# A change to a kernel

A Trainium2 kernel in raw Bass. Each change is traced through the code before it is run; then its result is given, and at the end why.

## The inputs

From the reference program:

~~~python
D_MODEL = 1024
BATCH = 1
SEQ = 256
DEPTH = 1
DEC_BATCH = 1
DEC_SEQ = 1024
PAST_LEN = 128
SSD_D_INNER = 1024
SSD_HEAD_DIM = 64
SSD_N_HEADS = SSD_D_INNER // SSD_HEAD_DIM
SSD_N_GROUPS = 2
SSD_D_STATE = 64
SSD_CONV = 5
SSD_CHUNK = 128
SSD_CONV_DIM = SSD_D_INNER + 2 * SSD_N_GROUPS * SSD_D_STATE
ATTN_HEADS = 8
ATTN_HEAD_DIM = 64
ATTN_V_DIM = 2 * ATTN_HEAD_DIM
ATTN_QK_WIDTH = ATTN_HEADS * 2 * ATTN_HEAD_DIM
ATTN_V_WIDTH = ATTN_HEADS * ATTN_V_DIM
Q_BLOCK = 128
REL_BUCKETS = 32
REL_MAX_DIST = 128
PEER_N_KEYS = 128
PEER_N_EXPERTS = PEER_N_KEYS * PEER_N_KEYS
PEER_HEADS = 8
PEER_D_KEY = 128
PEER_TOPK = 16
PEER_TOKEN_BLOCK = 128
IN_WIDTH = SSD_D_INNER + SSD_CONV_DIM + 2 * SSD_N_HEADS + 2 * ATTN_QK_WIDTH + ATTN_V_WIDTH + 2 * D_MODEL
EPS = 1e-6
kernel_name = "hybrid_ssd_diffattn_peer_encoder"
~~~

The reference program's inputs, by name, type and shape:

~~~text
x_prompt: float32 [1, 256, 1024]
x_sample: float32 [1, 1024, 1024]
rel_bias: float32 [32, 8]
norm1_gain: float32 [1, 1024]
w_in: float32 [1, 1024, 7456]
conv_w: float32 [1, 5, 1, 1280]
conv_b: float32 [1, 1280]
dt_bias_f: float32 [1, 16]
dt_bias_b: float32 [1, 16]
a_log_f: float32 [1, 16]
a_log_b: float32 [1, 16]
d_skip: float32 [1, 16]
ssd_norm_gain: float32 [1, 1024]
w_ssd_proj: float32 [1, 1024, 1024]
q_norm_gain: float32 [1, 64]
k_norm_gain: float32 [1, 64]
lambda_q1: float32 [1, 64]
lambda_k1: float32 [1, 64]
lambda_q2: float32 [1, 64]
lambda_k2: float32 [1, 64]
subln_gain: float32 [1, 128]
w_attn_proj: float32 [1, 1024, 1024]
w_out: float32 [1, 1024, 1024]
norm2_gain: float32 [1, 1024]
peer_w_q: float32 [1, 1024, 1024]
peer_sub_keys: float32 [1, 2, 128, 64]
peer_u: float32 [1, 16384, 1024]
peer_v: float32 [1, 16384, 1024]
~~~

## The kernel

This version passes the check below. Parts that the changes do not touch are left out, as marked.

~~~python
import math
from contextlib import ExitStack
import concourse.bass as bass
from concourse import mybir
F32 = mybir.dt.float32
U32 = mybir.dt.uint32
ALU = mybir.AluOpType
ACT = mybir.ActivationFunctionType
AX = mybir.AxisListType
P = 128
D = 1024
DC = D // P
PROMPT, SAMPLE = 256, 1024
T = PROMPT + SAMPLE
TB = T // P
SEQS = ((0, PROMPT), (PROMPT, SAMPLE))
SPANS = ((0, 512), (512, 512), (1024, 256))
EPS = 1e-6
SSD_HEADS, SSD_HD, STATE = 16, 64, 64
HEADS, HD = 8, 64
CONV = 5
CONV_TILES = 10
ROW_Z, ROW_XBC, ROW_Q, ROW_K, ROW_GS, ROW_GA = 0, 1024, 2304, 3328, 4352, 5376
PROJ_TILES = 50
KEYS, TOPK, PHEADS = 128, 16, 8
# ... lines 26 to 32 left out
    def __init__(self, eng, sem, base=0):
        self.eng, self.sem, self.n = eng, sem, base
    def step(self, ins):
        ins.then_inc(self.sem, 1)
        self.n += 1
    def settle(self):
        self.eng.wait_ge(self.sem, self.n)
    def link(self, ins):
        self.step(ins)
        self.settle()
# ... lines 43 to 56 left out
    c.ident = ctx.enter_context(nc.sbuf_tensor("ident", [P, P], F32))
    c.ones = ctx.enter_context(nc.sbuf_tensor("ones", [P, P], F32))
# ... lines 59 to 72 left out
def project(nc, c, x, gain1, w_feat, w_v, w_dt, feat, v_tok, dt_tok):
    with ExitStack() as ctx:
        sb = lambda n, s, d=F32: ctx.enter_context(nc.sbuf_tensor(n, s, d))
        sem = c.semaphore
        FR = mybir.dt.float32r
        PASSES = ((0, 0), (0, 1), (1, 0))
        x_in = [sb(f"x_in{b}", [P, D]) for b in range(2)]
# ... lines 80 to 91 left out
        turned = [ctx.enter_context(nc.psum_tensor(f"turned{b}", [P, 4, P], F32)) for b in range(2)]
# ... lines 93 to 95 left out
        sq_done, rt_done, rc_done = sem("p_sq_done"), sem("p_rt_done"), sem("p_rc_done")
        ms_done, x_scaled, x_turned = sem("p_ms_done"), sem("p_x_scaled"), sem("p_x_turned")
# ... lines 98 to 104 left out
        stored = [c.software_semaphore(f"p_stored{b}") for b in range(2)]
# ... lines 106 to 111 left out
        with nc.Block() as block:
# ... lines 113 to 194 left out
            def _(dve):
# ... lines 196 to 203 left out
                def x_part_lo(n):
                    at = (slice(None), slice(4, 8), slice(n * P, (n + 1) * P))
# ... lines 206 to 238 left out
            def _(pe):
                def tile_part(s, b, half):
                    t0, tn = SPANS[s]
# ... lines 242 to 293 left out
            def _(pool):
# ... lines 295 to 297 left out
                def x_part_lo(n):
                    at = (slice(None), slice(0, 4), slice(n * P, (n + 1) * P))
# ... lines 300 to 310 left out
                def store(n, b, i):
                    pool.wait_ge(evacuated[b], i + 1)
                    pool.dma_start(feat[bass.ds(n * P, P), :], out[b][:]).then_inc(stored[b], 16)
# ... lines 314 to 335 left out
def ssd(nc, c, feat, dt_tok, conv_w, conv_b, vec32, d_col, gain, yn_feat):
    QUADS, C4 = 4, 4 * SSD_HD
    EB = 4
    PADW = 2 * (CONV - 1) + T
    CONVW = PADW - (CONV - 1)
    CONV_AT = ((0, 0, PROMPT), (PROMPT + 4, PROMPT, SAMPLE))
    steps = []
    for t0, n in SEQS:
        lo, hi = t0 // P, (t0 + n) // P
# ... lines 345 to 364 stand in the diff
        dec = sb("dec", [P, TB, 16])
        xpad = [sb(f"xpad{j}", [P, PADW]) for j in range(2)]
        cacc = [sb(f"cacc{j}", [P, CONVW]) for j in range(2)]
        bT, cT = sb("bT", [P, T]), sb("cT", [P, T])
# ... lines 369 to 381 stand in the diff
        y_all = sb("y_all", [P, 8, T])
        seg = [[ps(f"seg{b}{d}", [P, 4, P]) for d in range(2)] for b in range(2)]
        pcs = [ps(f"pcs{b}", [P, 4, P]) for b in range(2)]
# ... lines 385 to 403 stand in the diff
        ncs_f = ncs.rearrange("p d c h -> p d (c h)")
        wst_f = wst.rearrange("p d c h -> p d (c h)")
        row_b = ROW_XBC + D
        with nc.Block() as block:
            @block.sync
            def _(sp):
                sp.dma_start(cw[:], conv_w).then_inc(small_in, 16)
                sp.dma_start(cb[:], conv_b).then_inc(small_in, 16)
                sp.dma_start(dcol[:], d_col).then_inc(small_in, 16)
                sp.dma_start(gcol[:], gain).then_inc(small_in, 16)
                sp.dma_start(v32[:], vec32.unsqueeze(0).broadcast_to([P, 2, 32])).then_inc(small_in, 16)
                with nc.allow_non_contiguous_dma(reason="32 step sizes of a token"):
                    sp.dma_start(dt[:], dt_tok.rearrange("(c p) n -> p c n", p=P)).then_inc(small_in, 16)
                sp.wait_ge(masks, 1)
                for j in range(2):
# ... lines 419 to 438 stand in the diff
                sp.wait_ge(out_stored, 8 * 16)
            @block.gpsimd
# ... lines 441 to 447 stand in the diff
                    out=out[:], in_=in_[:], compare_op=op, fill=fill, base=0, pattern=[[l, P]], channel_multiplier=k)
                sel(upto, c.ones, ALU.is_ge, 0.0, 1, -1)
                sel(since, c.ones, ALU.is_ge, 0.0, -1, 1)
                sel(after, c.ones, ALU.is_gt, 0.0, -1, 1)
                sel(before, c.ones, ALU.is_gt, 0.0, 1, -1)
# ... lines 453 to 481 stand in the diff
                act.wait_ge(dve_a, 2)
                for j, dst in enumerate((bT, cT)):
                    for at, t0, n in CONV_AT:
                        ins = nc.scalar.activation(dst[:, t0:t0 + n], cacc[j][:, at:at + n], ACT.Silu,
                                                   bias=cb[:, 8 + j:9 + j])
                    ins.then_inc(act_a, 1)
                act.wait_ge(dve_a, 3)
                nc.scalar.activation(tmp[1][:], tmp[0][:], ACT.Abs).then_inc(act_a, 1)
                act.wait_ge(act_a, 3)
                nc.scalar.activation(tmp[1][:], tmp[1][:], ACT.Exp, scale=-1.0).then_inc(act_a, 1)
# ... lines 492 to 497 stand in the diff
                for d in range(2):
                    ins = nc.scalar.activation(dec[64 * d:64 * d + 64].rearrange("p c h -> p (c h)"),
                                               pcs[d].rearrange("p a b -> p (a b)")[64 * d:64 * d + 64, 0:160], ACT.Exp)
                ins.then_inc(act_a, 1)
# ... lines 502 to 552 stand in the diff
                pe.wait_ge(act_a, 1)
                for ch in range(TB):
                    if ch >= 2:
                        pe.wait_ge(dve_a, 5 + ch - 1)
                    nc.tensor.transpose(py[ch % 2][:, 0:P], bT[:, ch * P:(ch + 1) * P], c.ident[:]).then_inc(pe_a, 1)
                pe.wait_ge(dve_a, 5 + TB)
                for bank, m, d in ((seg[0][0], upto, 0), (seg[0][1], since, 1), (seg[1][0], after, 0),
                                   (seg[1][1], before, 1), (pcs[0], c.ones, 0), (pcs[1], c.ones, 1)):
                    nc.tensor.matmul(bank.rearrange("p a b -> p (a b)")[:, 0:160], m[:],
                                     a[:, :, 16 * d:16 * d + 16], start=True, stop=True).then_inc(pe_a, 1)
                pe.wait_ge(act_a, 2)
                for k in range(2 * TB):
# ... lines 565 to 626 stand in the diff
            def _(dve):
                pa = Chain(dve, dve_a)
                dve.wait_ge(small_in, 96)
                dve.wait_ge(bc_in, 64)
                dq = Chain(dve, dve_q)
                def conv(j, tile, chain, done):
                    for k in range(CONV):
                        src, wk = xpad[j][:, k:k + CONVW], cw[:, tile, k:k + 1]
                        if k == 0:
                            ins = nc.vector.tensor_scalar(cacc[j][:], src, wk, None, ALU.mult)
                        else:
                            ins = nc.vector.scalar_tensor_tensor(out=cacc[j][:], in0=src, scalar=wk, in1=cacc[j][:],
                                                                 op0=ALU.mult, op1=ALU.add)
                        if k < CONV - 1:
# ... lines 641 to 648 stand in the diff
                        dve.wait_ge(conv_step, 2 * (CONV - 1) * q + ((CONV - 1) * j + k))
                        ins = nc.vector.scalar_tensor_tensor(out=cacc[j][:], in0=src, scalar=wk, in1=cacc[j][:],
                                                             op0=ALU.mult, op1=ALU.add)
                    ins.then_inc(conv_step if k < CONV - 1 else conv_done, 1)
                for j in range(2):
                    conv(j, 8 + j, dq.link, pa.step)
                tf = [t[:] for t in tmp]
                nc.vector.tensor_tensor(tf[0], dt[:], v32[:, 0:1, :].broadcast_to([P, TB, 32]), ALU.add).then_inc(dve_a, 1)
                dve.wait_ge(act_a, 4)
                nc.vector.tensor_scalar(tf[2], tf[1], 1.0, None, ALU.add).then_inc(dve_a, 1)
                dve.wait_ge(act_a, 6)
# ... lines 660 to 663 left out
                dq.link(nc.vector.tensor_tensor(tf[3], tf[3], dt[:], ALU.add))
                dq.link(nc.vector.reciprocal(tf[2], tf[2]))
                dq.link(nc.vector.tensor_tensor(tf[3], tf[3], tf[2], ALU.mult))
                dq.link(nc.vector.tensor_tensor(tf[3], tf[3], tf[1], ALU.mult))
# ... lines 668 to 780 stand in the diff
                                                       in1=cacc[g][:, 0:T], op0=ALU.mult, op1=ALU.mult).then_inc(norm_done, 1)
def attention(nc, c, feat, v_tok, rel_bias, bucket_hot, q_gain, k_gain, lam_vecs, sub_gain, o_feat):
    LEFT = SAMPLE - P
    STRIP = LEFT + SAMPLE
    RT = 2 * SAMPLE
    blocks = []
    groups = []
    for t0, n in SEQS:
# ... lines 789 to 802 left out
    EB = 5
    LAG = 3
    POOLED = 640
    assert NB % EB == 0 and NG == 3
    with ExitStack() as ctx:
        sb = lambda n, s, d=F32: ctx.enter_context(nc.sbuf_tensor(n, s, d))
        ps = lambda n, s: ctx.enter_context(nc.psum_tensor(n, s, F32))
        sem = c.semaphore
# ... lines 811 to 815 left out
        ROWS = 32 * len(SPANS)
        half_one = sb("half_one", [P, 2 * ROWS - 2])
        col_one = sb("col_one", [P, 2 * ROWS - 1])
        FR = mybir.dt.float32r
# ... lines 820 to 846 left out
        sums = tr[0].rearrange("p a b -> p (a b)")[0:ROWS, :]
# ... lines 848 to 854 left out
        root_in, root_done, rinv_done = sem("a_root_in"), sem("a_root_done"), sem("a_rinv_done")
# ... lines 856 to 859 left out
        nmx_done, exp_done, dve_q = sem("a_nmx_done"), sem("a_exp_done"), sem("a_dve_q")
# ... lines 861 to 867 left out
        with nc.Block() as block:
# ... lines 869 to 945 left out
            def _(act):
# ... lines 947 to 970 left out
                def keep_output(g, h):
                    q0, qn = groups[g][0], groups[g][1]
# ... lines 973 to 1232 left out
def mix(nc, c, feat, yn_feat, o_feat, w_ssd, w_attn, w_out, wo, mixed):
    FR = mybir.dt.float32r
# ... lines 1235 to 1237 left out
        sb = lambda n, s, d=F32: ctx.enter_context(nc.sbuf_tensor(n, s, d))
        sem = c.semaphore
        src = [sb(f"mx_src{j}", [P, DC, T], FR) for j in range(2)]
# ... lines 1241 to 1376 left out
        sb = lambda n, s, d=F32: ctx.enter_context(nc.sbuf_tensor(n, s, d))
        ps = lambda n, s: ctx.enter_context(nc.psum_tensor(n, s, F32))
        sem = c.semaphore
# ... lines 1380 to 1411 left out
        x_in = [sem(f"r_x_in{b}") for b in range(2)]
        h_stored = [sem(f"r_h_stored{b}") for b in range(2)]
        hn_stored = [sem(f"r_hn_stored{b}") for b in range(2)]
        h_sum, h_done, sq_done, rt_done, rc_done = (sem(f"r_{n}") for n in ("h_sum", "h_done", "sq_done", "rt_done", "rc_done"))
# ... lines 1416 to 1418 left out
        dve_q, dve_f, pos_done, gate_done = (sem(f"r_{n}") for n in ("dve_q", "dve_f", "pos_done", "gate_done"))
        marked, folded, pick_done = ([sem(f"r_{n}{j}") for j in range(2)] for n in ("marked", "folded", "pick_done"))
        shift_done, exp_done, turned, kept, stored = (sem(f"r_{n}") for n in ("shift_done", "exp_done", "turned", "kept", "stored"))
# ... lines 1422 to 1514 left out
                def keep_turned(n):
                    act.wait_ge(turned, n + 1)
                    nc.scalar.activation(out[:, :, n * P:(n + 1) * P], turn_ps[:, 0:3, :], ACT.Copy).then_inc(kept, 1)
# ... lines 1518 to 1651 left out
                    def step(ins):
                        ins.then_inc(dve_q, 1)
                        links[0] += 1
                    def settle():
                        dve.wait_ge(dve_q, n * PER + links[0])
                        beat()
# ... lines 1658 to 1748 left out
        sb = lambda n, s, d=F32: ctx.enter_context(nc.sbuf_tensor(n, s, d))
        sem = c.semaphore
# ... lines 1751 to 1898 left out
    bank = lambda t, odd: (RT * odd + ring(t)) % ORING
    assert 2 * RT % ORING == 0 and RB % GB == 0 and TURN % 2 == 0
    with ExitStack() as ctx:
        sb = lambda n, s, d=F32: ctx.enter_context(nc.sbuf_tensor(n, s, d))
        ps = lambda n, s: ctx.enter_context(nc.psum_tensor(n, s, F32))
        sem = c.semaphore
# ... lines 1905 to 1912 left out
        row = [sb(f"e_row{m}", [P, D]) for m in range(RB)]
# ... lines 1914 to 1921 left out
        x_in = [sem(f"e_x_in{k}") for k in range(DC)]
# ... lines 1923 to 1961 left out
                def ahead(p, first=False, more=True):
                    sp.wait_ge(u_lo, 2 * p + 2)
                    load_u(2 * p + 3, 1)
                    if not first:
                        sp.wait_ge(v_lo, 2 * p + 1)
                        load_v(2 * p + 1)
                    sp.wait_ge(v_lo, 2 * p + 2)
                    load_v(2 * p + 2)
                    sp.wait_ge(wt_done, NQ * p + 3)
                    load_g(2 * p + 2, 0)
                    if more:
                        sp.wait_ge(u_lo, 2 * p + 3)
                        load_u(2 * p + 4, 0)
                    sp.wait_ge(wt_done, NQ * p + 4)
                    load_g(2 * p + 3, 1)
# ... lines 1977 to 2194 left out
                    def outputs(back, *tiles):
                        for t in tiles:
                            if back and not first:
                                add_output(p - 1, t, 1 - odd, second)
                            elif not back and not last:
                                add_output(p, t, odd, first)
# ... lines 2201 to 2277 left out
    feat = scratch("feat_dram", (PROJ_TILES * P, T))
# ... lines 2279 to 2365 left out
~~~

## The check

Each version is built for the chip and then run in the instruction-level simulator with its race detector on. The run must end, and the outputs must be finite and agree with the reference within bounds. A version can fail by a data race, a semaphore race, a deadlock, NaN or inf, wrong values, a read of memory that it has not written, or a refusal by the build. The simulator fills memory that was never written with NaN and refuses most reads of bytes that still belong to an earlier tile.

## Change 1, to the kernel above

~~~diff
--- before.py
+++ after.py
@@ -345,20 +345,26 @@
         steps += [(lo + j, hi - 1 - j) for j in range(hi - lo - 1)]
     NS = len(steps)
     EARLY = (2, 5)
+    TURN_ORDER = [0, 1]
+    for j in range(4):
+        TURN_ORDER += [2 + j, TB - 1 - j]
+    LAST = QUADS * TB
+    SILU_AT = 3
+    TURNS_AT = {4 + j: (2 * j, 2 * j + 1) for j in range(TB // 2)}
+    TAPS_AT = {4: (0,), 5: (1,), 6: (2,), 7: (3,), 8: (4,), 9: (5,), 10: (6,), 11: (7, 8), 12: (9,)}
+    STEPS_AT = {5: (0,), 6: (1,), 7: (2,), 8: (3,), 9: (4, 5), 10: (6,), 11: (7,)}
+    def ahead(table, n):
+        q, at = divmod(n, TB)
+        return [(q + 1, i) for i in table.get(at, ())] + [(q, i) for i in table.get(at + TB, ()) if q]
     with ExitStack() as ctx:
         sb = lambda n, s, d=F32: ctx.enter_context(nc.sbuf_tensor(n, s, d))
         ps = lambda n, s: ctx.enter_context(nc.psum_tensor(n, s, F32))
         sem = c.semaphore
         upto, since = sb("upto", [P, P]), sb("since", [P, P])
-        after, before = sb("after", [P, P]), sb("before", [P, P])
         neg = [sb(f"neg{d}", [P, P]) for d in range(2)]
-        zero = sb("zero", [P, P])
         cw, cb = sb("cw", [P, CONV_TILES, CONV]), sb("cb", [P, CONV_TILES])
         dcol, gcol = sb("dcol", [P, 8]), sb("gcol", [P, 8])
-        v32 = sb("v32", [P, 2, 32])
         dt = sb("dt", [P, TB, 32])
-        tmp = [sb(f"sp{j}", [P, TB, 32]) for j in range(4)]
-        acol = sb("acol", [P, 32])
         a = sb("a", [P, TB, 32])
         ncs = sb("ncs", [P, 2, TB, 16])
         wst = sb("wst", [P, 2, TB, 16])
@@ -369,13 +375,16 @@
         b_tok = sb("b_tok", [P, TB, P])
         cdup = sb("cdup", [P, 2, T])
         cbT = sb("cbT", [P, 2, TB, P])
-        xT = [sb(f"xT{j}", [P, T]) for j in range(2)]
-        zT = [sb(f"zT{j}", [P, T]) for j in range(2)]
-        x_tok = sb("x_tok", [P, TB, C4])
-        a_st = sb("a_st", [P, 2, TB, 4])
-        b_st = sb("b_st", [P, TB, STATE])
+        xT = [[sb(f"xT{j}", [P, T]) for j in range(2)], [bT, cT]]
+        zT = [[sb(f"zT{b}{j}", [P, T]) for j in range(2)] for b in range(2)]
+        x_tok = [sb(f"x_tok{b}", [P, TB, C4]) for b in range(2)]
         xw = [[sb(f"xw{j}{d}", [P, C4]) for d in range(2)] for j in range(2)]
-        prev = sb("prev", [P, TB, C4])
+        after, before, zero = (t[:, 0:P] for t in (xw[0][0], xw[0][1], xw[1][0]))
+        spare = x_tok[1].rearrange("p a b -> p (a b)")
+        tmp = [spare[:, 320 * j:320 * (j + 1)].rearrange("p (a b) -> p a b", b=32) for j in range(4)]
+        acol = spare[:, 1280:1312]
+        v32 = spare[:, 1312:1376].rearrange("p (a b) -> p a b", b=32)
+        prev = [sb(f"prev{b}", [P, TB, C4]) for b in range(2)]
         scan_t = sb("scan_t", [P, C4])
         e = [[sb(f"e{b}{d}", [P, 4, P]) for d in range(2)] for b in range(EB)]
         ecs = [sb(f"ecs{b}", [P, 4, P]) for b in range(EB)]
@@ -385,19 +394,20 @@
         py = [ps(f"py{b}", [P, 512]) for b in range(2)]
         sg = [seg[0][0], seg[0][1], seg[1][0], seg[1][1]]
         sums = [seg[0], seg[1], pcs]
+        turn_bank = [t.rearrange("p a b -> p (a b)")[:, 0:C4] for t in sg], py[0][:, C4:2 * C4]
+        state_bank = [t[:, 0:C4] for t in py], py[1][:, C4:2 * C4]
         small_in, bc_in = sem("s_small_in"), sem("s_bc_in")
         masks = sem("s_masks")
         dve_a, act_a, pe_a = sem("s_dve_a"), sem("s_act_a"), sem("s_pe_a")
         dup_in = sem("s_dup_in")
-        x_in, z_in = sem("s_x_in"), sem("s_z_in")
+        x_in, z_in = sem("s_x_in"), [sem(f"s_z_in{b}") for b in range(2)]
         quad_done, conv_done, silu_done = sem("s_quad_done"), sem("s_conv_done"), sem("s_silu_done")
         x_turned, x_tok_done = sem("s_x_turned"), sem("s_x_tok_done")
         xw_done, states_done, scanned = sem("s_xw_done"), sem("s_states_done"), sem("s_scanned")
         masked, exp_done = sem("s_masked"), sem("s_exp_done")
         cs_done, ecs_done, ce_done = sem("s_cs_done"), sem("s_ecs_done"), sem("s_ce_done")
-        dt_done, m_done, y_done, y_read = sem("s_dt_done"), sem("s_m_done"), sem("s_y_done"), sem("s_y_read")
+        m_done, y_done, y_read = sem("s_m_done"), sem("s_y_done"), sem("s_y_read")
         conv_step, wst_ready = sem("s_conv_step"), sem("s_wst_ready")
-        quad_set = sem("s_quad_set")
         z_done, dve_q = sem("s_z_done"), sem("s_dve_q")
         sq_done, sum_done, root_done = sem("s_sq_done"), sem("s_sum_done"), sem("s_root_done")
         norm_done, out_stored, sem_recip = sem("s_norm_done"), sem("s_out_stored"), sem("s_recip_done")
@@ -419,20 +429,33 @@
                     for at, t0, n in CONV_AT:
                         sp.dma_start(xpad[j][:, at + 2:at + 2 + n],
                                      feat[row_b + j * P:row_b + (j + 1) * P, t0:t0 + n]).then_inc(bc_in, 16)
+                def load_x(q, j):
+                    for at, t0, n in CONV_AT:
+                        row = ROW_XBC + (2 * q + j) * P
+                        sp.dma_start(xpad[j][:, at + 2:at + 2 + n], feat[row:row + P, t0:t0 + n]).then_inc(x_in, 16)
+                def load_z(q):
+                    for j in range(2):
+                        row = ROW_Z + (2 * q + j) * P
+                        sp.dma_start(zT[q % 2][j][:], feat[row:row + P, :]).then_inc(z_in[q % 2], 16)
+                for j in range(2):
+                    sp.wait_ge(dve_a, j + 1)
+                    load_x(0, j)
                 sp.wait_ge(act_a, 3)
                 for g in range(2):
                     for half in range(2):
                         sp.dma_start(cdup[64 * half:64 * half + 64, g, :], cT[64 * g:64 * g + 64, :]).then_inc(dup_in, 16)
-                sp.wait_ge(dve_a, 2)
-                with sp.Fori(0, QUADS) as q:
-                    sp.wait_ge(conv_done, 2 * q)
+                for j in range(2):
+                    sp.wait_ge(conv_done, j + 1)
+                    load_x(1, j)
+                load_z(0)
+                load_z(1)
+                for q in range(2, QUADS):
                     for j in range(2):
-                        for at, t0, n in CONV_AT:
-                            sp.dma_start(xpad[j][:, at + 2:at + 2 + n],
-                                         feat[bass.ds(ROW_XBC + j * P + q * 2 * P, P), t0:t0 + n]).then_inc(x_in, 16)
-                    sp.wait_ge(quad_done, q)
-                    for j in range(2):
-                        sp.dma_start(zT[j][:], feat[bass.ds(ROW_Z + j * P + q * 2 * P, P), :]).then_inc(z_in, 16)
+                        sp.wait_ge(conv_done, 2 * (q - 1) + j + 1)
+                        load_x(q, j)
+                for q in range(2, QUADS):
+                    sp.wait_ge(quad_done, q - 1)
+                    load_z(q)
                 for k in range(8):
                     sp.wait_ge(norm_done, k + 1)
                     sp.dma_start(yn_feat[k * P:(k + 1) * P, :], y_all[:, k, :]).then_inc(out_stored, 16)
@@ -441,7 +464,8 @@
             def _(pool):
                 for j in range(2):
                     pool.memset(xpad[j][:], 0.0)
-                pool.memset(prev[:], 0.0)
+                for b in range(2):
+                    pool.memset(prev[b][:], 0.0)
                 pool.memset(zero[:], 0.0).then_inc(masks, 1)
                 pool.wait_ge(masks, 1)
                 sel = lambda out, in_, op, fill, l, k: pool.affine_select(
@@ -453,29 +477,26 @@
                 sel(neg[0], zero, ALU.is_ge, -1e30, 1, -1)
                 sel(neg[1], zero, ALU.is_ge, -1e30, -1, 1).then_inc(masks, 1)
                 pool.wait_ge(wst_ready, 1)
-                with pool.Fori(0, QUADS) as q:
-                    pool.wait_ge(x_tok_done, (q + 1) * TB)
-                    for k in range(NS):
-                        if k >= 2:
-                            pool.wait_ge(states_done, q * NS + k - 1)
-                        for d, ch in enumerate(steps[k]):
-                            ins = nc.gpsimd.tensor_tensor(
-                                xw[k % 2][d].rearrange("p (h e) -> p h e", h=4), x_tok[:, ch, :].rearrange("p (h e) -> p h e", h=4),
-                                wst[:, d, ch, bass.ds(4 * q, 4)].unsqueeze(2).broadcast_to([P, 4, 64]), ALU.mult)
-                        ins.then_inc(xw_done, 1)
-                    for ch in range(TB):
-                        b = ch % 2
-                        n = q * TB + ch
-                        pool.wait_ge(ecs_done, n + 1)
-                        nc.gpsimd.tensor_tensor(ecs[ch % EB][:], ecs[ch % EB][:],
-                                                cdup[:, bass.ds(q // 2, 1), ch * P:(ch + 1) * P].broadcast_to([P, 4, P]),
-                                                ALU.mult).then_inc(ce_done, 1)
-                        for d in range(2):
-                            pool.wait_ge(exp_done, 2 * n + d + 1)
-                            ins = nc.gpsimd.tensor_tensor(e[ch % EB][d][:], e[ch % EB][d][:],
-                                                          dt[:, ch, bass.ds(16 * d + 4 * q, 4)].unsqueeze(2).broadcast_to([P, 4, P]),
-                                                          ALU.mult)
-                        ins.then_inc(dt_done, 1)
+                def weigh(q, k):
+                    pool.wait_ge(x_tok_done, q * TB + min(2 * (k + 1), TB))
+                    if q * NS + k >= 2:
+                        pool.wait_ge(states_done, q * NS + k - 1)
+                    for d, ch in enumerate(steps[k]):
+                        ins = nc.gpsimd.tensor_tensor(
+                            xw[k % 2][d].rearrange("p (h e) -> p h e", h=4), x_tok[q % 2][:, ch, :].rearrange("p (h e) -> p h e", h=4),
+                            wst[:, d, ch, 4 * q:4 * q + 4].unsqueeze(2).broadcast_to([P, 4, 64]), ALU.mult)
+                    ins.then_inc(xw_done, 1)
+                for k in range(NS):
+                    weigh(0, k)
+                for n in range(LAST):
+                    q, ch = divmod(n, TB)
+                    pool.wait_ge(ecs_done, n + 1)
+                    nc.gpsimd.tensor_tensor(ecs[n % EB][:], ecs[n % EB][:],
+                                            cdup[:, q // 2:q // 2 + 1, ch * P:(ch + 1) * P].broadcast_to([P, 4, P]),
+                                            ALU.mult).then_inc(ce_done, 1)
+                    for qn, k in ahead(STEPS_AT, n):
+                        if qn < QUADS:
+                            weigh(qn, k)
             @block.scalar
             def _(act):
                 act.wait_ge(small_in, 96)
@@ -492,6 +513,8 @@
                 nc.scalar.activation(acol[:], v32[:, 1, :], ACT.Exp).then_inc(act_a, 1)
                 act.wait_ge(dve_a, 4)
                 nc.scalar.activation(tmp[3][:], tmp[2][:], ACT.Ln).then_inc(act_a, 1)
+                act.wait_ge(dve_a, 5)
+                nc.scalar.activation(tmp[1][:], tmp[2][:], ACT.Ln).then_inc(act_a, 1)
                 act.wait_ge(pe_a, TB + 6)
                 for d in range(2):
                     nc.scalar.activation(wst_f[:, d, :], seg[1][d].rearrange("p a b -> p (a b)")[:, 0:160], ACT.Exp)
@@ -502,51 +525,64 @@
                 for k in range(2 * TB):
                     act.wait_ge(pe_a, TB + 6 + k + 1)
                     nc.scalar.activation(cbT[:, k // TB, k % TB, :], py[k % 2][:, 0:P], ACT.Copy).then_inc(act_a, 1)
-                with act.Fori(0, QUADS) as q:
-                    act.wait_ge(y_read, q * TB)
+                def silu_x(q):
                     for j in range(2):
                         act.wait_ge(conv_done, 2 * q + j + 1)
                         for at, t0, n in CONV_AT:
-                            ins = nc.scalar.activation(xT[j][:, t0:t0 + n], cacc[j][:, at:at + n], ACT.Silu,
-                                                       bias=cb[:, bass.ds(2 * q + j, 1)])
+                            ins = nc.scalar.activation(xT[q % 2][j][:, t0:t0 + n], cacc[j][:, at:at + n], ACT.Silu,
+                                                       bias=cb[:, 2 * q + j:2 * q + j + 1])
                         ins.then_inc(silu_done, 1)
-                    for ch in range(TB):
-                        act.wait_ge(x_turned, q * TB + ch + 1)
-                        nc.scalar.activation(x_tok[:, ch, :], sg[ch % 4].rearrange("p a b -> p (a b)")[:, 0:C4],
-                                             ACT.Copy).then_inc(x_tok_done, 1)
-                    act.wait_ge(z_in, (q + 1) * 32)
+                def silu_z(q):
+                    act.wait_ge(z_in[q % 2], (q // 2 + 1) * 32)
                     for j in range(2):
-                        ins = nc.scalar.activation(zT[j][:], zT[j][:], ACT.Silu)
+                        ins = nc.scalar.activation(zT[q % 2][j][:], zT[q % 2][j][:], ACT.Silu)
                     ins.then_inc(z_done, 1)
-                    def exp_sums(ch):
-                        n = q * TB + ch
-                        act.wait_ge(cs_done, n + 1)
-                        if ch >= EB:
-                            act.wait_ge(y_done, n - EB + 1)
-                        for d in range(2):
-                            r = slice(64 * d, 64 * d + 64)
-                            ins = nc.scalar.activation(ecs[ch % EB][r], sums[ch % 3][d][r], ACT.Exp)
-                        ins.then_inc(ecs_done, 1)
-                    def exp_decays(ch):
-                        act.wait_ge(masked, q * TB + ch + 1)
-                        for d in range(2):
-                            for h in range(4):
-                                ins = nc.scalar.activation(e[ch % EB][d][:, h, :], e[ch % EB][d][:, h, :], ACT.Exp,
-                                                           bias=ncs[:, d, ch, bass.ds(4 * q + h, 1)])
-                            ins.then_inc(exp_done, 1)
-                    for ch in range(TB):
-                        exp_sums(ch)
-                        if ch:
-                            exp_decays(ch - 1)
-                    exp_decays(TB - 1)
+                def keep_turned(q, i):
+                    act.wait_ge(x_turned, q * TB + i + 1)
+                    bank = turn_bank[0][i % 4] if q == 0 else turn_bank[1]
+                    nc.scalar.activation(x_tok[q % 2][:, TURN_ORDER[i], :], bank, ACT.Copy).then_inc(x_tok_done, 1)
+                def exp_sums(n):
+                    act.wait_ge(cs_done, n + 1)
+                    if n >= EB:
+                        act.wait_ge(y_done, n - EB + 1)
+                    for d in range(2):
+                        r = slice(64 * d, 64 * d + 64)
+                        ins = nc.scalar.activation(ecs[n % EB][r], sums[n % 3][d][r], ACT.Exp)
+                    ins.then_inc(ecs_done, 1)
+                def exp_decays(n):
+                    q, ch = divmod(n, TB)
+                    act.wait_ge(masked, n + 1)
+                    for d in range(2):
+                        for h in range(4):
+                            ins = nc.scalar.activation(e[n % EB][d][:, h, :], e[n % EB][d][:, h, :], ACT.Exp,
+                                                       bias=ncs[:, d, ch, 4 * q + h:4 * q + h + 1])
+                    ins.then_inc(exp_done, 1)
+                silu_x(0)
+                for i in range(TB):
+                    keep_turned(0, i)
+                for n in range(LAST):
+                    q, at = divmod(n, TB)
+                    exp_sums(n)
+                    if n:
+                        exp_decays(n - 1)
+                    if at == SILU_AT:
+                        silu_z(q)
+                        if q + 1 < QUADS:
+                            act.wait_ge(y_read, q * TB)
+                            silu_x(q + 1)
+                    for qn, i in ahead(TURNS_AT, n):
+                        if qn < QUADS:
+                            act.wait_ge(y_done, (qn - 1) * TB)
+                            keep_turned(qn, i)
+                exp_decays(LAST - 1)
                 act.wait_ge(quad_done, QUADS)
                 for k in range(8):
                     if k >= 2:
                         act.wait_ge(sum_done, k - 1)
-                    nc.scalar.activation(xT[k % 2][:], y_all[:, k, :], ACT.Square).then_inc(sq_done, 1)
+                    nc.scalar.activation(xT[0][k % 2][:], y_all[:, k, :], ACT.Square).then_inc(sq_done, 1)
                 for g in range(2):
                     act.wait_ge(root_done, 2 * g + 1)
-                    nc.scalar.activation(zT[g][:], zT[g][:], ACT.Sqrt).then_inc(root_done, 1)
+                    nc.scalar.activation(zT[0][g][:], zT[0][g][:], ACT.Sqrt).then_inc(root_done, 1)
             @block.tensor
             def _(pe):
                 pe.wait_ge(masks, 2)
@@ -565,62 +601,83 @@
                     g, ch = k // TB, k % TB
                     rows = slice(64 * g, 64 * g + 64)
                     if k >= 2:
-                        pe.wait_ge(act_a, 7 + k - 1)
+                        pe.wait_ge(act_a, 8 + k - 1)
                     nc.tensor.matmul(py[k % 2][:, 0:P], bT[rows, ch * P:(ch + 1) * P], cT[rows, ch * P:(ch + 1) * P],
                                      start=True, stop=True).then_inc(pe_a, 1)
-                pe.wait_ge(act_a, 7 + 2 * TB)
+                pe.wait_ge(act_a, 8 + 2 * TB)
                 pe.wait_ge(dve_a, 5 + TB + 3)
-                with pe.Fori(0, QUADS) as q:
-                    pe.wait_ge(quad_done, q)
-                    pe.wait_ge(silu_done, 2 * q + 2)
-                    for ch in range(TB):
-                        if ch >= 4:
-                            pe.wait_ge(x_tok_done, q * TB + ch - 3)
-                        for j in range(2):
-                            last = nc.tensor.transpose(sg[ch % 4][:, j, :], xT[j][:, ch * P:(ch + 1) * P], c.ident[:])
-                        last.then_inc(x_turned, 1)
-                    pe.wait_ge(quad_set, q + 1)
-                    pe.wait_ge(x_tok_done, (q + 1) * TB)
-                    def cumulate(ch):
-                        n = q * TB + ch
-                        if ch >= 3:
-                            pe.wait_ge(masked, n - 2)
-                        for d, m in enumerate((upto, since)):
-                            for h in range(4):
-                                last = nc.tensor.matmul(sums[ch % 3][d][:, h, :], a_st[:, d, ch, h:h + 1].broadcast_to([P, P]), m[:],
-                                                        start=True, stop=True)
-                        last.then_inc(cs_done, 1)
-                    for ch in range(3):
-                        cumulate(ch)
-                    for k, (cf, cb_) in enumerate(steps):
-                        pe.wait_ge(xw_done, q * NS + k + 1)
-                        if k >= 2:
-                            pe.wait_ge(scanned, q * NS + k - 1)
-                        for d, ch in enumerate((cf, cb_)):
-                            last = nc.tensor.matmul(py[k % 2][64 * d:64 * d + 64, 0:C4], b_st[:, ch, :], xw[k % 2][d][:],
+                def turn_x(q, i):
+                    ch = TURN_ORDER[i]
+                    if q == 0 and i >= 4:
+                        pe.wait_ge(x_tok_done, i - 3)
+                    if q:
+                        pe.wait_ge(x_tok_done, q * TB + i)
+                    bank = turn_bank[0][i % 4] if q == 0 else turn_bank[1]
+                    for j in range(2):
+                        last = nc.tensor.transpose(bank[:, j * P:(j + 1) * P], xT[q % 2][j][:, ch * P:(ch + 1) * P], c.ident[:])
+                    last.then_inc(x_turned, 1)
+                def cumulate(n):
+                    q, ch = divmod(n, TB)
+                    if n >= 3:
+                        pe.wait_ge(masked, n - 2)
+                    for d, m in enumerate((upto, since)):
+                        for h in range(4):
+                            at = 16 * d + 4 * q + h
+                            last = nc.tensor.matmul(sums[n % 3][d][:, h, :], a[:, ch, at:at + 1].broadcast_to([P, P]), m[:],
                                                     start=True, stop=True)
-                        last.then_inc(states_done, 1)
-                    pe.wait_ge(scanned, (q + 1) * NS)
-                    def outputs(ch, b, n):
-                        pe.wait_ge(m_done, n + 1)
-                        pe.wait_ge(ce_done, n + 1)
-                        if ch >= 2:
-                            pe.wait_ge(y_read, n - 1)
-                        for h in range(4):
-                            o = py[b][64 * (h % 2):64 * (h % 2) + 64, (h // 2) * P:(h // 2 + 1) * P]
-                            nc.tensor.matmul(o, x_tok[:, ch, h * 64:(h + 1) * 64], e[ch % EB][0][:, h, :], start=True, stop=False)
-                            last = nc.tensor.matmul(o, prev[:, ch, h * 64:(h + 1) * 64], ecs[ch % EB][:, h, :], start=False, stop=True)
-                        last.then_inc(y_done, 1)
-                    for ch in range(3, TB + 3):
-                        if ch < TB:
-                            cumulate(ch)
-                        outputs(ch - 3, (ch - 3) % 2, q * TB + ch - 3)
+                    last.then_inc(cs_done, 1)
+                def states(q, k):
+                    g = q // 2
+                    pe.wait_ge(xw_done, q * NS + k + 1)
+                    if q:
+                        pe.wait_ge(scanned, q * NS + k)
+                    elif k >= 2:
+                        pe.wait_ge(scanned, k - 1)
+                    bank = state_bank[1] if q else state_bank[0][k % 2]
+                    for d, ch in enumerate(steps[k]):
+                        last = nc.tensor.matmul(bank[64 * d:64 * d + 64, :], b_tok[:, ch, 64 * g:64 * g + 64], xw[k % 2][d][:],
+                                                start=True, stop=True)
+                    last.then_inc(states_done, 1)
+                def outputs(n):
+                    q, ch = divmod(n, TB)
+                    if ch == 0:
+                        pe.wait_ge(scanned, (q + 1) * NS)
+                    pe.wait_ge(m_done, n + 1)
+                    pe.wait_ge(ce_done, n + 1)
+                    if n >= 2:
+                        pe.wait_ge(y_read, n - 1)
+                    for h in range(4):
+                        o = py[n % 2][64 * (h % 2):64 * (h % 2) + 64, (h // 2) * P:(h // 2 + 1) * P]
+                        nc.tensor.matmul(o, x_tok[q % 2][:, ch, h * 64:(h + 1) * 64], e[n % EB][0][:, h, :], start=True, stop=False)
+                        last = nc.tensor.matmul(o, prev[q % 2][:, ch, h * 64:(h + 1) * 64], ecs[n % EB][:, h, :], start=False, stop=True)
+                    last.then_inc(y_done, 1)
+                pe.wait_ge(silu_done, 2)
+                for i in range(TB):
+                    turn_x(0, i)
+                pe.wait_ge(x_tok_done, TB)
+                for n in range(3):
+                    cumulate(n)
+                for k in range(NS):
+                    states(0, k)
+                for n in range(3, LAST + 3):
+                    if n < LAST:
+                        cumulate(n)
+                    turns = [(qn, i) for qn, i in ahead(TURNS_AT, n) if qn < QUADS]
+                    for qn, i in turns[:1]:
+                        pe.wait_ge(silu_done, 2 * (qn + 1))
+                        turn_x(qn, i)
+                    outputs(n - 3)
+                    for qn, i in turns[1:]:
+                        turn_x(qn, i)
+                    for qn, k in ahead(STEPS_AT, n):
+                        if qn < QUADS:
+                            states(qn, k)
                 for k in range(8):
                     g = k // 4
                     pe.wait_ge(sq_done, k + 1)
                     for s, (t0, tn) in enumerate(SPANS):
                         bank = (seg[0][0], seg[0][1], seg[1][0], seg[1][1], pcs[0], pcs[1])[3 * g + s]
-                        last = nc.tensor.matmul(bank.rearrange("p a b -> p (a b)")[:, 0:tn], c.ones[:], xT[k % 2][:, t0:t0 + tn],
+                        last = nc.tensor.matmul(bank.rearrange("p a b -> p (a b)")[:, 0:tn], c.ones[:], xT[0][k % 2][:, t0:t0 + tn],
                                                 start=(k % 4 == 0), stop=(k % 4 == 3))
                     last.then_inc(sum_done, 1)
             @block.vector
@@ -641,8 +698,15 @@
                             chain(ins)
                         else:
                             done(ins)
-                def tap(q, j, k):
-                    src, wk = xpad[j][:, k:k + CONVW], cw[:, bass.ds(2 * q + j, 1), k:k + 1].rearrange("p a b -> p (a b)")
+                def tap(q, i):
+                    j, k = divmod(i, CONV)
+                    if k == 0:
+                        dve.wait_ge(x_in, (q + 1) * 64)
+                        if q:
+                            dve.wait_ge(silu_done, 2 * (q - 1) + j + 1)
+                        else:
+                            dve.wait_ge(act_a, j + 1)
+                    src, wk = xpad[j][:, k:k + CONVW], cw[:, 2 * q + j, k:k + 1]
                     if k == 0:
                         ins = nc.vector.tensor_scalar(cacc[j][:], src, wk, None, ALU.mult)
                     else:
@@ -668,113 +732,116 @@
                 dq.link(nc.vector.tensor_scalar(tf[0], tf[0], 0.0, None, ALU.max))
                 dq.link(nc.vector.tensor_tensor(dt[:], tf[3], tf[0], ALU.add))
                 dq.link(nc.vector.tensor_tensor(a[:], dt[:], acol[:].unsqueeze(1).broadcast_to([P, TB, 32]), ALU.mult))
+                nc.vector.tensor_scalar(tf[2], dt[:], 2e-38, None, ALU.max)
                 nc.vector.tensor_scalar(a[:], a[:], -1.0, None, ALU.mult).then_inc(dve_a, 1)
                 for ch in range(TB):
                     dve.wait_ge(pe_a, ch + 1)
                     nc.vector.tensor_copy(b_tok[:, ch, :], py[ch % 2][:, 0:P]).then_inc(dve_a, 1)
                 dve.wait_ge(pe_a, TB + 2)
+                dve.wait_ge(act_a, 7)
                 for d in range(2):
-                    nc.vector.tensor_scalar(ncs_f[:, d, :], seg[0][d].rearrange("p a b -> p (a b)")[:, 0:160], -1.0, None,
-                                            ALU.mult).then_inc(dve_a, 1)
-                dve.wait_ge(x_in, 64)
-                dve.wait_ge(act_a, 2)
-                for k in range(CONV):
-                    tap(0, 0, k)
-                dve.wait_ge(act_a, 7)
+                    nc.vector.scalar_tensor_tensor(
+                        out=ncs[:, d], in0=seg[0][d].rearrange("p a b -> p (a b)")[:, 0:160].rearrange("p (c h) -> p c h", h=16),
+                        scalar=-1.0, in1=tmp[1][:, :, 16 * d:16 * d + 16], op0=ALU.mult, op1=ALU.add).then_inc(dve_a, 1)
+                for i in range(CONV):
+                    tap(0, i)
+                dve.wait_ge(act_a, 8)
                 for d in range(2):
                     ins = nc.vector.tensor_tensor(wst[:, d], wst[:, d], dt[:, :, 16 * d:16 * d + 16], ALU.mult)
                 ins.then_inc(dve_a, 1)
-                for k in range(CONV):
-                    tap(0, 1, k)
+                for i in range(CONV, 2 * CONV):
+                    tap(0, i)
                 dve.wait_ge(dup_in, 64)
-                dve.wait_ge(act_a, 7 + 2 * TB)
+                dve.wait_ge(act_a, 8 + 2 * TB)
                 pa.n = 5 + TB + 3
                 pa.settle()
                 dve.nop().then_inc(wst_ready, 1)
-                base = dq.n
-                PER = NS + TB
-                def quad(q, more):
-                    k0 = [0]
-                    def link(ins):
-                        ins.then_inc(dve_q, 1)
-                        k0[0] += 1
-                        dve.wait_ge(dve_q, q * PER + (base + k0[0]))
-                    dve.wait_ge(quad_done, q)
+                def add_mask(n):
+                    dve.wait_ge(ecs_done, n + 1)
+                    if n >= EB:
+                        dve.wait_ge(y_done, n - EB + 1)
                     for d in range(2):
-                        nc.vector.tensor_copy(a_st[:, d], a[:, :, bass.ds(16 * d + 4 * q, 4)])
-                    nc.vector.tensor_copy(b_st[:], b_tok[:, :, bass.ds((q // 2) * 64, 64)]).then_inc(quad_set, 1)
-                    def add_mask(ch):
-                        n = q * TB + ch
-                        dve.wait_ge(ecs_done, n + 1)
-                        if ch >= EB:
-                            dve.wait_ge(y_done, n - EB + 1)
-                        for d in range(2):
-                            ins = nc.vector.tensor_tensor(e[ch % EB][d][:], sums[ch % 3][d][:],
-                                                          neg[d][:].unsqueeze(1).broadcast_to([P, 4, P]), ALU.add)
-                        ins.then_inc(masked, 1)
-                    for k, (cf, cb_) in enumerate(steps):
-                        h4 = lambda ap: ap.rearrange("p (h e) -> p h e", h=4)
-                        if k:
-                            dve.wait_ge(scanned, q * NS + k)
-                        for d, ch in enumerate((cf, cb_)):
-                            r = slice(64 * d, 64 * d + 64)
-                            ins = nc.vector.tensor_tensor(h4(scan_t[r, :]), h4(prev[r, ch, :]),
-                                                          dec[r, ch, bass.ds(4 * q, 4)].unsqueeze(2).broadcast_to([64, 4, 64]), ALU.mult)
-                        link(ins)
-                        dve.wait_ge(states_done, q * NS + k + 1)
-                        for d, ch in enumerate((cf + 1, cb_ - 1)):
-                            r = slice(64 * d, 64 * d + 64)
-                            ins = nc.vector.tensor_tensor(prev[r, ch, :], scan_t[r, :], py[k % 2][r, 0:C4], ALU.add)
-                        ins.then_inc(scanned, 1)
-                        if k in EARLY:
-                            add_mask(EARLY.index(k))
-                    def matrix(ch):
-                        n = q * TB + ch
-                        m = e[ch % EB][0][:]
-                        dve.wait_ge(dt_done, n + 1)
-                        link(nc.vector.tensor_tensor(m, m, e[ch % EB][1][:], ALU.add))
-                        nc.vector.tensor_tensor(m, m, cbT[:, bass.ds(q // 2, 1), ch, :].broadcast_to([P, 4, P]),
-                                                ALU.mult).then_inc(m_done, 1)
-                    def add_skip(ch, b, n):
-                        dve.wait_ge(y_done, n + 1)
-                        for j in range(2):
-                            ins = nc.vector.scalar_tensor_tensor(
-                                out=y_all[:, bass.ds(2 * q + j, 1), ch * P:(ch + 1) * P].rearrange("p a t -> p (a t)"),
-                                in0=xT[j][:, ch * P:(ch + 1) * P], scalar=dcol[:, bass.ds(2 * q + j, 1)],
-                                in1=py[b][:, j * P:(j + 1) * P], op0=ALU.mult, op1=ALU.add)
-                        ins.then_inc(y_read, 1)
-                    for ch in range(TB + 3):
-                        if len(EARLY) <= ch < TB:
-                            add_mask(ch)
-                        if more and ch < TB:
-                            if ch == 0:
-                                dve.wait_ge(x_in, (q + 2) * 64)
-                                dve.wait_ge(silu_done, 2 * q + 2)
-                            tap(q + 1, ch // CONV, ch % CONV)
-                        if 0 < ch <= TB:
-                            matrix(ch - 1)
-                        if ch >= 3:
-                            add_skip(ch - 3, (ch - 3) % 2, q * TB + ch - 3)
+                        ins = nc.vector.tensor_tensor(e[n % EB][d][:], sums[n % 3][d][:],
+                                                      neg[d][:].unsqueeze(1).broadcast_to([P, 4, P]), ALU.add)
+                    ins.then_inc(masked, 1)
+                h4 = lambda ap: ap.rearrange("p (h e) -> p h e", h=4)
+                def decay(q, k):
+                    if q * NS + k:
+                        dve.wait_ge(scanned, q * NS + k)
+                    for d, ch in enumerate(steps[k]):
+                        r = slice(64 * d, 64 * d + 64)
+                        ins = nc.vector.tensor_tensor(h4(scan_t[r, :]), h4(prev[q % 2][r, ch, :]),
+                                                      dec[r, ch, 4 * q:4 * q + 4].unsqueeze(2).broadcast_to([64, 4, 64]), ALU.mult)
+                    dq.step(ins)
+                def advance(q, k):
+                    dq.settle()
+                    dve.wait_ge(states_done, q * NS + k + 1)
+                    bank = state_bank[1] if q else state_bank[0][k % 2]
+                    for d, ch in enumerate((steps[k][0] + 1, steps[k][1] - 1)):
+                        r = slice(64 * d, 64 * d + 64)
+                        ins = nc.vector.tensor_tensor(prev[q % 2][r, ch, :], scan_t[r, :], bank[r, :], ALU.add)
+                    ins.then_inc(scanned, 1)
+                def matrix(n):
+                    q, ch = divmod(n, TB)
+                    m = e[n % EB][0][:]
+                    dve.wait_ge(exp_done, n + 1)
+                    dq.link(nc.vector.tensor_tensor(m, m, e[n % EB][1][:], ALU.add))
+                    nc.vector.tensor_tensor(m, m, cbT[:, q // 2:q // 2 + 1, ch, :].broadcast_to([P, 4, P]),
+                                            ALU.mult).then_inc(m_done, 1)
+                def add_skip(n):
+                    q, ch = divmod(n, TB)
+                    dve.wait_ge(y_done, n + 1)
+                    for j in range(2):
+                        ins = nc.vector.scalar_tensor_tensor(
+                            out=y_all[:, 2 * q + j, ch * P:(ch + 1) * P], in0=xT[q % 2][j][:, ch * P:(ch + 1) * P],
+                            scalar=dcol[:, 2 * q + j:2 * q + j + 1], in1=py[n % 2][:, j * P:(j + 1) * P],
+                            op0=ALU.mult, op1=ALU.add)
+                    ins.then_inc(y_read, 1)
+                def gate_quad(q):
                     dve.wait_ge(y_read, (q + 1) * TB)
                     dve.wait_ge(z_done, q + 1)
                     for j in range(2):
-                        yq = y_all[:, bass.ds(2 * q + j, 1), :].rearrange("p a t -> p (a t)")
-                        ins = nc.vector.tensor_tensor(yq, yq, zT[j][:], ALU.mult)
+                        ins = nc.vector.tensor_tensor(y_all[:, 2 * q + j, :], y_all[:, 2 * q + j, :], zT[q % 2][j][:], ALU.mult)
                     ins.then_inc(quad_done, 1)
-                    assert k0[0] == PER
-                with dve.Fori(0, QUADS - 1) as q:
-                    quad(q, True)
-                quad(QUADS - 1, False)
-                assert TB == 2 * CONV
+                for k in range(NS):
+                    decay(0, k)
+                    tap(1, k)
+                    advance(0, k)
+                    if k in EARLY:
+                        add_mask(EARLY.index(k))
+                tap(1, NS)
+                tap(1, NS + 1)
+                assert NS + 2 == 2 * CONV
+                for n in range(LAST + 3):
+                    if len(EARLY) <= n < LAST:
+                        add_mask(n)
+                    scans = [(qn, k) for qn, k in ahead(STEPS_AT, n) if qn < QUADS]
+                    for qn, k in scans[:1]:
+                        decay(qn, k)
+                    for qn, i in ahead(TAPS_AT, n):
+                        if qn + 1 < QUADS:
+                            tap(qn + 1, i)
+                    for qn, k in scans[:1]:
+                        advance(qn, k)
+                    if 0 < n <= LAST:
+                        matrix(n - 1)
+                    for qn, k in scans[1:]:
+                        decay(qn, k)
+                    if n >= 3:
+                        add_skip(n - 3)
+                    for qn, k in scans[1:]:
+                        advance(qn, k)
+                    if n % TB == 2 and n > TB:
+                        gate_quad(n // TB - 1)
                 for g in range(2):
                     dve.wait_ge(sum_done, 4 * g + 4)
                     for s, (t0, tn) in enumerate(SPANS):
                         bank = (seg[0][0], seg[0][1], seg[1][0], seg[1][1], pcs[0], pcs[1])[3 * g + s]
-                        ins = nc.vector.tensor_scalar(zT[g][:, t0:t0 + tn], bank.rearrange("p a b -> p (a b)")[:, 0:tn],
+                        ins = nc.vector.tensor_scalar(zT[0][g][:, t0:t0 + tn], bank.rearrange("p a b -> p (a b)")[:, 0:tn],
                                                       1.0 / 512, EPS, ALU.mult, ALU.add)
                     ins.then_inc(root_done, 1)
                     dve.wait_ge(root_done, 2 * g + 2)
-                    nc.vector.reciprocal(cacc[g][:, 0:T], zT[g][:]).then_inc(sem_recip, 1)
+                    nc.vector.reciprocal(cacc[g][:, 0:T], zT[0][g][:]).then_inc(sem_recip, 1)
                     dve.wait_ge(sem_recip, g + 1)
                     for k in range(4 * g, 4 * g + 4):
                         nc.vector.scalar_tensor_tensor(out=y_all[:, k, :], in0=y_all[:, k, :], scalar=gcol[:, k:k + 1],
~~~

### Trace

1. The hunks, in order.
- Tables `TURN_ORDER`, `TURNS_AT`, `TAPS_AT`, `STEPS_AT` and `ahead`; TB = 10, NS = 1 + 7 = 8, LAST = 40.
- SBUF: `after`, `before`, `zero` become views of `xw`; `tmp`, `acol`, `v32` views of `x_tok[1]`; `xT[1]` is `[bT, cT]`; `zT`, `x_tok`, `prev` doubled; `a_st`, `b_st` removed.
- PSUM: `turn_bank[1] = py[0][:, C4:2 * C4]`, `state_bank[1] = py[1][:, C4:2 * C4]`; `z_in` split; `dt_done`, `quad_set` removed.
- SP: `load_x`, `load_z` unrolled.
- Pool: `weigh` interleaved with the `ecs` product; the dt product goes.
- ACT: one new `Ln` on `act_a`; unrolled `silu_x`, `silu_z`, `keep_turned`; `exp_done` once per n.
- PE: `act_a` waits 7 to 8; `turn_x`, `states`, `outputs` interleaved.
- DVE: new `max` into `tf[2]`; `ncs` gains `tmp[1]`; `decay`, `advance`, `tap`, `gate_quad` interleaved.

2. Semaphore counts. `act_a`: Silu 1 and 2, Abs 3, Exp 4, `acol` 5, first `Ln` 6, new `Ln` 7, `dec` 8, `cbT` copies 9 to 28. `act_a >= 8 + k - 1` at k = 2 is 9, the copy of k = 0; `8 + 2 * TB` is 28. `dve_a`: convs 1 and 2, then 3, 4, `a * -1` is 5, `b_tok` 6 to 15, `ncs` 16 and 17, `wst` 18 = `5 + TB + 3`. Every constant matches.

3. The added `tensor_scalar(tf[2], dt[:], 2e-38, ...)` carries no increment. Its read of `dt` follows the `dq.link` on the `dt` write, and the last earlier read of `tf[2]` is linked too. ACT reads `tmp[2]` after `act.wait_ge(dve_a, 5)`, raised by the next DVE instruction. The Trainium skill, page "PSUM — Partial Sum Buffer", gives the VectorE queue as strict FIFO, which is issue order; whether the successor's increment covers this write for the detector, the Trainium skill does not say. A possible SBUF race, kept open. The new `Ln` overwrites `tmp[1]`, whose DVE read is linked before `dve_a` 5.

4. Space. Added per partition: two `zT` 10240 B, `x_tok` 10240, `prev` 10240. Removed: `after`, `before`, `zero` 1536, `v32` 256, `tmp` 5120, `acol` 128, `a_st` 320, `b_st` 2560 = 9920. Net +20800 B. The printed `ssd` tiles come to about 205 KiB: `y_all` 40960, `xpad` and `cacc` 20576, `bT`/`cT`, `cdup`, `cbT`, `xT` 10240 each, `zT`, `x_tok`, `prev` 20480 each, `e` and `ecs` 24576, `b_tok` 5120, `xw` 4096, `scan_t` 1024, four masks 2048, `dt` and `a` 2560, `ncs` and `wst` 2560, `dec` 640, `cw`/`cb`/`dcol`/`gcol` 304. The sum is 206864 B, plus 1024 for `ident` and `ones`: 207888 B, about 5,000 B under about 208 KiB. Other allocations of `c` are in left-out lines. PSUM stays at 4 + 2 + 2 = 8 banks.

5. Aliases. `after` and `before` are read by PE before `pe_a` 16; `weigh(0, 0)` writes `xw[0]` behind `wst_ready`, which follows `act_a >= 28`. `wst_ready` sits on a `nop`, but `pa.settle()` and the `act_a` wait stand before it and wait on completions. `x_tok[1]` is first written by `keep_turned(1, 0)` at n = 4, after `masked`, far behind the `ncs` reads of `tmp[1]`. `silu_x(1)` overwrites `bT`, `cT` after the `cbT` copies (`pe_a` 36) and after `masked >= 3`, which DVE raises behind `dup_in >= 64`. These orders hold.

6. SP and DMA counts. `load_x(0, j)` follows `dve_a >= j + 1`, the last read of `xpad[j]`. `tap` waits `x_in >= (q + 1) * 64`. Can quad 1 loads fill the count of 64? `load_x(1, 0)` needs `conv_done >= 1`, which follows that very wait, so no. For 128: `load_x(2, 0)` needs `conv_done >= 3`, raised by `tap(1, 4)`, after `tap(1, 0)` passed 128. `load_z(2)` waits `quad_done >= 1`, after `z_done` 1 and so after `z_in[0] >= 32`. Each wait has one set of increments.

7. `turn_order` against `weigh`. `steps` is (0,1), (2,9), (3,8), (4,7), (5,6), (6,5), (7,4), (8,3); `TURN_ORDER` is 0, 1, 2, 9, 3, 8, 4, 7, 5, 6. Counted within a quad, `x_tok_done >= min(2 * (k + 1), TB)` supplies the chunks of step k. Values: `exp(seg + mask - cs + ln dt)` equals the old product with `dt`, which is consistent.

8. Bank `py[0]`. It is `[P, 512]` fp32, 2048 B, one bank. `outputs(n)` for even n writes columns 0:256; `turn_bank[1]` is columns 256:512 of the same bank, all 128 partitions. The PSUM page of step 3 states that two different engines on one bank and quadrant at once collide, whether the columns are the same or disjoint, reads against reads included. Does the schedule keep them apart?

9. PE loop by hand. n = 4: `cumulate(4)`, `turn_x(1, 0)` into `py[0]` high, `outputs(1)` into `py[1]`, `turn_x(1, 1)` after `x_tok_done >= 11`. n = 5: `cumulate(5)`, `turn_x(1, 2)` after `x_tok_done >= 12`, which raises `x_turned` to 13, then at once `outputs(2)` into `py[0]` low. `outputs(2)` waits `m_done >= 3`, `ce_done >= 3`, `y_read >= 1`. ACT at n = 5 runs `exp_sums(5)`, `exp_decays(4)`, then `keep_turned(1, 2)`, which waits `y_done >= 0` and `x_turned >= 13` and reads `py[0]` high. `m_done` 3 needs only `exp_done` 3, from ACT's n = 3; `ce_done` 3 needs `ecs_done` 3; `y_read` 1 is `add_skip(0)`. None depends on `x_tok_done` 13. In the other direction, `exp_decays(4)` needs `masked >= 5` from DVE's n = 4, which waits `y_done >= 1` only; `exp_sums(5)` waits `y_done >= 2`, the end of `outputs(1)`. Nothing orders the ACT read against the PE write of `outputs(2)` on that bank, and both are released by the same transposes.

10. An earlier pair. DVE's `add_skip(0)` at n = 3 reads `py[0]` low after `y_done >= 1`. PE's `turn_x(1, 0)` at n = 4 waits `masked >= 3` (DVE n = 2), `silu_done >= 4`, `x_tok_done >= 10`. `silu_x(1)` waits `y_read >= 0`; `exp_sums(3)` and `exp_decays(2)` before it need no `y_read`. So this PE write and that DVE read of one bank are unordered as well. In the passing code the transposes went to `sg` and states ended before any output of the same quad.

11. Bank `py[1]`. `states(1, 0)` at PE n = 5 writes the high half; `add_skip(1)` (DVE n = 4) reads the low half. `states(1, 0)` waits `xw_done >= 9` and `scanned >= 8`; `weigh(1, 0)` follows `ecs_done >= 6`, which gives no `y_read` 2. Another unordered pair. The written-bits are safe: each two-matmul group in `outputs` is issued back to back, with no `start=True` between.

12. Deadlock. PE `turn_x(1, 1)` needs ACT n = 4, which needs `cs_done` 5, `masked` 4, `y_done` 1, all issued earlier. `outputs(10)` at n = 13 needs `scanned >= 16`; `STEPS_AT[11]` gives step 7 at n = 11. `gate_quad(3)` runs at n = 42 after `add_skip(39)`. No cycle shows in these trips.

13. Weighing. The build should fit by about 5 KB, subject to unseen allocations. The step 3 write is a possible race met first; the shared banks of steps 9 to 11 lack any order on every schedule from quad 1 onward. Both are data races. A pass needs a detector that ignores disjoint columns of one bank and accepts the successor's increment. The forecast is a data race, most likely a bank conflict on `py[0]`.

Verdict before the run: it fails with a data race (chance of passing: 27 in 100).

### Result

The version failed with a data race.

~~~text
PsumBankConflict: PSUM bank conflict (core 0): PE WRITE(py0) and the earlier DVE READ(py0) both use PSUM bank 6, partitions 0-31, and nothing orders them: the earlier instruction is DVE instruction #196 and engine PE is only synchronized with DVE instructions through #188.
Prior Instruction I-4354 : DVE TensorScalarPtr out=[dt.float32@y_all_set+1280:[[10240, 128], [1, 128]]] in=[dt.float32@xT1_set:[[1280, 128], [1, 128]], dt.float32@dcol_set+1:[[8, 128], [1, 1]], dt.float32@py0_set+128:[[512, 128], [1, 128]]] op0=AluOpType.mult reverse0=False op1=AluOpType.add reverse1=False apply_transpose=False is_tensor_scalar_addr=False is_scalar_tensor_tensor=True is_tensor_tensor_scan=False negate_second_output=False  update:S[s_y_read]++1
Current Instruction I-3173 :  PE Matmult wait:S[s_x_tok_done]>=10 out=[dt.float32@py0_set+256:[[512, 128], [1, 128]]] in=[dt.float32@ident_set:[[128, 128], [1, 128]], dt.float32@bT_set:[[1280, 128], [1, 128]]] start_tensor_calc=True stop_tensor_calc=True is_transpose=True tile_size=(128, 128) tile_position=(0, 0) 
~~~

## Trying a fix

Step 10: `add_skip(0)`'s j = 1 instruction #196 reads `py0+128`; `turn_x(1, 0)`, waiting for `x_tok_done >= 10`, writes `py0+256`, bank 6. PE knows DVE through #188. Steps 9 and 11 name sibling gaps. The repair: whole-bank handovers, with transposes and first states ahead of `outputs`, avoiding a wait cycle.

~~~diff
--- before.py
+++ after.py
@@ -660,17 +660,27 @@
                 for k in range(NS):
                     states(0, k)
+                n_kept, n_scanned = TB, NS
                 for n in range(3, LAST + 3):
                     if n < LAST:
                         cumulate(n)
                     turns = [(qn, i) for qn, i in ahead(TURNS_AT, n) if qn < QUADS]
-                    for qn, i in turns[:1]:
+                    scans = [(qn, k) for qn, k in ahead(STEPS_AT, n) if qn < QUADS]
+                    if turns or scans:
+                        pe.wait_ge(y_read, n - 3)
+                    for qn, i in turns:
                         pe.wait_ge(silu_done, 2 * (qn + 1))
                         turn_x(qn, i)
+                        n_kept += 1
+                    for qn, k in scans[:1]:
+                        states(qn, k)
+                        n_scanned += 1
+                    if (n - 3) % 2 == 0:
+                        pe.wait_ge(x_tok_done, n_kept)
+                    else:
+                        pe.wait_ge(scanned, n_scanned)
                     outputs(n - 3)
-                    for qn, i in turns[1:]:
-                        turn_x(qn, i)
-                    for qn, k in ahead(STEPS_AT, n):
-                        if qn < QUADS:
-                            states(qn, k)
+                    for qn, k in scans[1:]:
+                        states(qn, k)
+                        n_scanned += 1
                 for k in range(8):
                     g = k // 4
~~~

`y_read >= n - 3` covers every earlier `add_skip` before either high half is written. Even outputs then wait for all ACT copies, odd outputs for all issued scans. DVE's first `advance` precedes its `add_skip`, and the second state sits beside an even output, so no wait cycle appears. No space or semaphore is added. The risk is a fault the first race hid, in the aliases or a left-out line; a pass remains more likely. Chance of passing: 84 in 100.

The patched version passed the check.

The pass confirms that the printed race is gone and that the new waits make no cycle; it does not test each wait alone, and the patched version was not run on a chip. It cures the fault: both `py` banks now pass between engines only behind waits. At n = 10, 20 and 30, `y_read >= n - 4` would do. Given up is some overlap of `outputs` with ACT's copies and DVE's scans.

## Why change 1 failed

The rule that decides the case is in the message and in the PSUM page that step 8 cites: order is owed per bank and partitions, not per column. Before the change the transposes went to `sg` behind `quad_done`, and `outputs` began only after `scanned >= (q + 1) * NS`, so `py` never held a transpose or state of the next quad while its outputs were still being read.

The hazard is real on the chip whenever the two accesses overlap in time: the Trainium skill, page "PSUM — Partial Sum Buffer", reports that a TensorE write overlapping a VectorE read in one bank and quadrant, even on disjoint columns, raises a collision error, and that colliding reads mostly return wrong data.

The trace in hindsight. The forecast was right. Steps 8 and 10 decided it. Step 10 gives PE's wait as "`masked >= 3`": `cumulate(4)` waits `masked >= 2`, and 3 reaches PE through `silu_done`. Step 4's "about 205 KiB" is 206864 B, 202 KiB; the fit rested on left-out allocations, and the build fitted. Step 3's doubt: the patched version keeps the `max` into `tf[2]` without an increment, so the checker accepts it. The pairs of steps 9 and 11 were not reported, and no run shown isolates them; the patched version keeps both shared banks and orders those pairs.

To carry over. When a change places a new PSUM result in the unused columns of an existing tile, treat the whole 2 KiB bank as shared: for every two accesses to one bank and quadrant by different engines, reads included, find the waits that put one after the other, whatever the columns. Then check that the added waits can be met in each engine's own order of work.
